# Rework of the GLA log-sigmoid gate: which engine reads the gate logits from PSUM, and the semaphores around it

A Trainium2 kernel in raw Bass, reviewed for correctness before it was run.

## The reference

~~~python
import jax, jax.numpy as jnp
from jax import lax
import numpy as np
D_MODEL = 1024
BATCH = 1
SEQ = 512
DEPTH = 2
N_MEM = 256
N_MIXERS = 2
N_GLA = (DEPTH + 1) // 2
N_CONV = DEPTH // 2
GLA_HEADS = 4
GLA_DK = 128
GLA_DV = 256
GLA_QK = GLA_HEADS * GLA_DK
GLA_V = GLA_HEADS * GLA_DV
GLA_GATE_RANK = 16
GLA_GATE_NORM = 16.0
GLA_CHUNK = 64
CONV_CH = D_MODEL
CONV_WIDTH = 31
MEM_HEADS = 4
MEM_DH = 128
MEM_W = MEM_HEADS * MEM_DH
D_FF = 2816
ALPHA = (2 * DEPTH) ** 0.25
BETA = (8 * DEPTH) ** -0.25
LN_EPS = 1e-5
RMS_EPS = 1e-6
GLA_IN = 2 * GLA_QK + 2 * GLA_V + GLA_GATE_RANK + MEM_W
GLA_OUT_IN = GLA_V + MEM_W
CONV_IN = 2 * CONV_CH + MEM_W
CONV_OUT_IN = CONV_CH + MEM_W
kernel_name = "hybrid_gla_conformer_deepnorm_memory"
def layer_norm(x, g, b):
    xf = x.astype(jnp.float32)
    mu = jnp.mean(xf, -1, keepdims=True)
    var = jnp.mean(jnp.square(xf - mu), -1, keepdims=True)
    return ((xf - mu) * lax.rsqrt(var + LN_EPS) * g + b).astype(x.dtype)
def swiglu(x, w_gu, w_down):
    a, b = jnp.split(x @ w_gu, 2, axis=-1)
    return (jax.nn.silu(a) * b) @ w_down
def mem_attention(qm, mem, w_kv):
    B, S, _ = qm.shape
    k, v = jnp.split(mem @ w_kv, 2, axis=-1)
    q = qm.reshape(B, S, MEM_HEADS, MEM_DH)
    k = k.reshape(B, -1, MEM_HEADS, MEM_DH)
    v = v.reshape(B, -1, MEM_HEADS, MEM_DH)
    s = jnp.einsum('bshd,bmhd->bhsm', q, k).astype(jnp.float32) * (MEM_DH ** -0.5)
    p = jax.nn.softmax(s, axis=-1).astype(v.dtype)
    o = jnp.einsum('bhsm,bmhd->bshd', p, v)
    return o.reshape(B, S, MEM_W)
def gla_mix(h, w_gate2, b_gate, g_onorm):
    B, S, _ = h.shape
    N, C = S // GLA_CHUNK, GLA_CHUNK
    splits = [GLA_QK, 2 * GLA_QK, 2 * GLA_QK + GLA_V, 2 * GLA_QK + 2 * GLA_V,
              2 * GLA_QK + 2 * GLA_V + GLA_GATE_RANK]
    q, k, v, r, a, qm = jnp.split(h, splits, axis=-1)
    f32 = jnp.float32
    lg = jax.nn.log_sigmoid((a @ w_gate2 + b_gate).astype(f32)) / GLA_GATE_NORM
    def chunks(t, d):
        return t.astype(f32).reshape(B, N, C, GLA_HEADS, d).transpose(1, 0, 3, 2, 4)
    qc = chunks(q, GLA_DK) * (GLA_DK ** -0.5)
    kc = chunks(k, GLA_DK)
    vc = chunks(v, GLA_DV)
    bcum = jnp.cumsum(chunks(lg, GLA_DK), axis=3)
    b_last = bcum[:, :, :, -1, :]
    qe = qc * jnp.exp(bcum)
    ke = kc * jnp.exp(-bcum)
    kd = kc * jnp.exp(b_last[:, :, :, None, :] - bcum)
    causal = jnp.tril(jnp.ones((C, C), dtype=bool))
    att = jnp.where(causal, jnp.einsum('nbhid,nbhjd->nbhij', qe, ke), 0.0)
    o_intra = jnp.einsum('nbhij,nbhje->nbhie', att, vc)
    def step(state, inp):
        qe_n, kd_n, v_n, bl_n = inp
        o = jnp.einsum('bhcd,bhde->bhce', qe_n, state)
        state = state * jnp.exp(bl_n)[..., None] + jnp.einsum('bhcd,bhce->bhde', kd_n, v_n)
        return state, o
    s0 = jnp.zeros((B, GLA_HEADS, GLA_DK, GLA_DV), f32)
    _, o_inter = lax.scan(step, s0, (qe, kd, vc, b_last))
    o = (o_intra + o_inter).transpose(1, 0, 3, 2, 4).reshape(B, S, GLA_HEADS, GLA_DV)
    o = o * lax.rsqrt(jnp.mean(jnp.square(o), -1, keepdims=True) + RMS_EPS) * g_onorm
    o = o.reshape(B, S, GLA_V) * jax.nn.silu(r.astype(f32))
    return o.astype(h.dtype), qm
def conv_mix(h, w_dw, b_dw, ln_g, ln_b):
    a, gt, qm = jnp.split(h, [CONV_CH, 2 * CONV_CH], axis=-1)
    u = a * jax.nn.sigmoid(gt)
    u = lax.conv_general_dilated(
        u, w_dw[:, None, :], window_strides=(1,), padding=[(CONV_WIDTH - 1, 0)],
        dimension_numbers=('NWC', 'WIO', 'NWC'), feature_group_count=CONV_CH) + b_dw
    u = jax.nn.silu(layer_norm(u, ln_g, ln_b))
    return u, qm
def setup_inputs(seed: int = 0) -> dict:
    key = jax.random.key(seed)
    ks = jax.random.split(key, 20)
    nrm = lambda k, shape, s: jax.random.normal(k, shape, jnp.float32) * s
    return {
        "x": nrm(ks[0], (BATCH, SEQ, D_MODEL), 1.0),
        "mem": nrm(ks[1], (BATCH, N_MEM, D_MODEL), 1.0),
        "ln_g": 1.0 + nrm(ks[2], (DEPTH, 3, D_MODEL), 0.01),
        "ln_b": nrm(ks[3], (DEPTH, 3, D_MODEL), 0.01),
        "ffn1_w_gu": nrm(ks[4], (DEPTH, D_MODEL, 2 * D_FF), D_MODEL ** -0.5),
        "ffn1_w_down": nrm(ks[5], (DEPTH, D_FF, D_MODEL), BETA * D_FF ** -0.5),
        "ffn2_w_gu": nrm(ks[6], (DEPTH, D_MODEL, 2 * D_FF), D_MODEL ** -0.5),
        "ffn2_w_down": nrm(ks[7], (DEPTH, D_FF, D_MODEL), BETA * D_FF ** -0.5),
        "mem_w_kv": nrm(ks[8], (DEPTH, D_MODEL, 2 * MEM_W), D_MODEL ** -0.5),
        "gla_w_in": nrm(ks[9], (N_GLA, D_MODEL, GLA_IN), D_MODEL ** -0.5),
        "gla_w_gate2": nrm(ks[10], (N_GLA, GLA_GATE_RANK, GLA_QK), GLA_GATE_RANK ** -0.5),
        "gla_b_gate": nrm(ks[11], (N_GLA, GLA_QK), 0.01),
        "gla_g_onorm": 1.0 + nrm(ks[12], (N_GLA, GLA_DV), 0.01),
        "gla_w_out": nrm(ks[13], (N_GLA, GLA_OUT_IN, D_MODEL), BETA * GLA_OUT_IN ** -0.5),
        "conv_w_in": nrm(ks[14], (N_CONV, D_MODEL, CONV_IN), D_MODEL ** -0.5),
        "conv_w_dw": nrm(ks[15], (N_CONV, CONV_WIDTH, CONV_CH), CONV_WIDTH ** -0.5),
        "conv_b_dw": nrm(ks[16], (N_CONV, CONV_CH), 0.01),
        "conv_ln_g": 1.0 + nrm(ks[17], (N_CONV, CONV_CH), 0.01),
        "conv_ln_b": nrm(ks[18], (N_CONV, CONV_CH), 0.01),
        "conv_w_out": nrm(ks[19], (N_CONV, CONV_OUT_IN, D_MODEL), BETA * CONV_OUT_IN ** -0.5),
    }
def reference(x, mem, ln_g, ln_b, ffn1_w_gu, ffn1_w_down, ffn2_w_gu, ffn2_w_down, mem_w_kv,
              gla_w_in, gla_w_gate2, gla_b_gate, gla_g_onorm, gla_w_out,
              conv_w_in, conv_w_dw, conv_b_dw, conv_ln_g, conv_ln_b, conv_w_out):
    for i in range(DEPTH):
        j = i // N_MIXERS
        x = layer_norm(ALPHA * x + 0.5 * swiglu(x, ffn1_w_gu[i], ffn1_w_down[i]), ln_g[i, 0], ln_b[i, 0])
        if i % N_MIXERS == 0:
            y, qm = gla_mix(x @ gla_w_in[j], gla_w_gate2[j], gla_b_gate[j], gla_g_onorm[j])
            w_out = gla_w_out[j]
        else:
            y, qm = conv_mix(x @ conv_w_in[j], conv_w_dw[j], conv_b_dw[j], conv_ln_g[j], conv_ln_b[j])
            w_out = conv_w_out[j]
        m = mem_attention(qm, mem, mem_w_kv[i])
        x = layer_norm(ALPHA * x + jnp.concatenate([y, m], axis=-1) @ w_out, ln_g[i, 1], ln_b[i, 1])
        x = layer_norm(ALPHA * x + 0.5 * swiglu(x, ffn2_w_gu[i], ffn2_w_down[i]), ln_g[i, 2], ln_b[i, 2])
    return x
_drawn_inputs = setup_inputs
def setup_inputs(seed=0):
    import zlib
    import numpy as np
    out = dict(_drawn_inputs(seed))
    spreads = {}
    factors = {'gla_w_gate2': 3.108,
     'gla_b_gate': 24.252,
     'gla_g_onorm': 55.629,
     'conv_b_dw': 8.0,
     'conv_ln_g': 53.668,
     'conv_ln_b': 54.165,
     'mem': 3.328,
     'mem_w_kv': 3.24}
    for name, (base, spread) in spreads.items():
        noise = np.random.default_rng([zlib.crc32(name.encode()), seed]).standard_normal(out[name].shape)
        drawn = base * np.exp(spread * noise) if base else spread * noise
        out[name] = __import__('jax').numpy.asarray(drawn.astype(out[name].dtype))
    for name, factor in factors.items():
        out[name] = (out[name] * factor).astype(out[name].dtype)
    return out
~~~

## The kernel before

This version failed with a data race:

~~~text
PsumBankConflict: PSUM bank conflict (core 0): Activation READ(bank6) and the earlier DVE READ(bank6) both use PSUM bank 6, partitions 0-31, and nothing orders them: the earlier instruction is DVE instruction #176 and engine Activation is only synchronized with DVE instructions through #173. Two engines may not access one 2048-byte PSUM bank within the same 32-partition quadrant at the same time, reads included and whether or not their bytes overlap (here partitions 0-127 on DVE and 0-127 on Activation): the bank is one single-ported RAM per partition and the hardware does not arbitrate. On trn2 the NEFF runs to completion and NRT reports TRAINIUM_NC_ERROR_TYPE_PSUM_COLLISION (NRT_EXEC_COMPLETED_WITH_ERR, code 1004), a colliding read can return corrupted data and a colliding Activation or DVE write is mostly dropped; measured for every pairing of a PE write, an Activation read or write and a DVE read or write in one block, clean across quadrants and across banks. Order the two with a semaphore wait, or put them on different banks. (neuron-cc's scheduler fences such pairs, in a pass concourse does not run; Tile serializes the accesses to each PSUM bank.)
[cut]
~~~

Parts that the change does not touch are left out, as marked.

~~~python
from contextlib import ExitStack
import concourse.bass as bass
from concourse import mybir
ALU = mybir.AluOpType
ACT = mybir.ActivationFunctionType
F32 = mybir.dt.float32
F32R = mybir.dt.float32r
I32 = mybir.dt.int32
AX_X = mybir.AxisListType.X
P = 128
SEQ = 512
D = 1024
DK = D // P
TB = SEQ // P
NMEM = 256
MB = NMEM // P
FF = 2816
FK = FF // P
HEADS = 4
DKH = 128
CHUNK = 64
NCH = SEQ // CHUNK
RANK = 16
WIDTH = 31
PAD = WIDTH - 1
DEPTH = 2
ALPHA = (2 * DEPTH) ** 0.25
LN_EPS = 1e-5
RMS_EPS = 1e-6
GATE_NORM = 16.0
MEM_SCALE = P ** -0.5
GLA_SCALE = DKH ** -0.5
OUT_K = 12
ALIGN = 112
ROW_G, ROW_B = 0, DEPTH * 3 * DK
ROW_BDW = 2 * ROW_B
ROW_CG, ROW_CB = ROW_BDW + DK, ROW_BDW + 2 * DK
ROW_GATE = ROW_BDW + 3 * DK
ROW_ONORM = ROW_GATE + HEADS
ROWS = ROW_ONORM + 2
KV_N = 0
N_FFN = FK + 16
FFN_N = [8, 70, 108, 168]
GLA_N, GLA_OUT_N = 46, 62
CONV_N, CONV_OUT_N = 146, 160
DIAG_N = CONV_N + 10
N_CHUNKS = 206
DOWN_K = [4, 4, 7, 7]
A_K, B_K = 4, 8
PE_C = 6
TAPS_K = [8, 8, 8, 7]
LN_FFN = [0, 2, 3, 6]
LN_GLA_OUT, LN_CONV, LN_CONV_OUT = 1, 4, 5
LN_ROW = {0: 0, 1: 1, 2: 2, 3: 3, 5: 4, 6: 5}
HALVED = [6, 6, 6, 6, DK, 6, 6]
UNIT = [0, 2, 4, 6, 8, 9, 11]
HALF = SEQ // 2
def before(counts):
    return [sum(counts[:i]) for i in range(len(counts))]
Y_BASE = before(HALVED)
ACC_BASE = before([d - 1 for d in HALVED])
HALF_BASE = before([2 * (DK - d) for d in HALVED])
EVEN_BASE = before([6, 6, 6, 6, 0, 6, 6])
DOWN_BANKS = [(6, 7), (0, 1), (2, 3), ((0, 1), (2, 3))]
OUT_BANKS = [(0, 1), (2, 3), (0, 1), ((2, 3), (4, 6))]
FIN_BANK = [0, 1, 4, 6]
# ... lines 67 to 74 left out
RES_BASE = [0, 8, 24, 32, 40, 40, 56]
RES_PER = {0: 1, 1: 2, 2: 1, 3: 1, 5: 2, 6: 1}
def build(nc, a, out):
    kv_dram = nc.dram_tensor("kv_scratch", (DEPTH, P, 2048), F32, kind="Internal").ap()
    with ExitStack() as ctx:
        def sem(name):
            return ctx.enter_context(nc.semaphore(name))
        def views(*specs):
            got = []
            with ExitStack() as part:
                for n, (name, shape, dt) in enumerate(specs):
                    got.append(part.enter_context(nc.sbuf_tensor(name, shape, dt)))
            return got
        def sb(name, shape, dt=F32):
            return ctx.enter_context(nc.sbuf_tensor(name, shape, dt))
# ... lines 90 to 135 left out
        Z_BANK = [6, 7, 5, 4]
        V_BANK = [4, 5, 0, 1, 4, 5, 6, 7]
        att_mask, reset, exp_a, exp_b, gate_t = usum, qsum, shift, delta, rstd
        att = [att0[:, :, :], sq[0].rearrange("p (b i) -> p b i", b=TB)]
        a_t = sq[1][0:2 * RANK, :]
        w_gate2 = act_out[0][0:2 * RANK, :]
        gate_exp = [shift, delta, act_out[1], sq[0]]
        uflat = u[:, :, :].rearrange("p k s -> p (k s)")
        kv_of = [uflat[:, 0:2048], kv_c[:, :]]
        pp_of = [uflat[:, 2048:4096], pp_c[:, :]]
        qm_of = [qm_g, qm_c]
        mo_hi_of, mo_lo_of = [mo_hi_g, mo_hi_c], [mo_lo_g, mo_lo_c]
        bank = [ctx.enter_context(nc.psum_tensor(f"bank{i}", [P, SEQ], F32)) for i in range(8)]
        spare_hi, spare_lo = xhi[:, :, HALF:SEQ], xlo[:, :, HALF:SEQ]
        def mean_at(ln):
            return bank[6][:, :] if HALVED[ln] == DK else bank[5][:, HALF:SEQ]
        rows_loaded, mem_loaded, x_loaded, consts, gate_w_loaded = (
            sem(n) for n in ("rows_loaded", "mem_loaded", "x_loaded", "consts", "gate_w_loaded"))
        raw_loaded = [sem("raw_loaded0"), sem("raw_loaded1")]
        hi_ready, lo_ready, w_used = sem("hi_ready"), sem("lo_ready"), sem("w_used")
        tr_done, tr_evac = sem("tr_done"), sem("tr_evac")
        mem_hi_ready, mem_ready = sem("mem_hi_ready"), sem("mem_ready")
        kv_evac, kvv_done, kvv_evac, kv_stored, kv_loaded = (
            sem(n) for n in ("kv_evac", "kvv_done", "kvv_evac", "kv_stored", "kv_loaded"))
        silu_done, mul_done, h_hi_done, h_done = (
            sem(n) for n in ("silu_done", "mul_done", "h_hi_done", "h_done"))
        y_even, y_evac, res_done, u0_ready, u_acc, q_acc, sq_done = (
            sem(n) for n in ("y_even", "y_evac", "res_done", "u0_ready", "u_acc", "q_acc", "sq_done"))
        shift_mm, shift_ready, stats_mm, stat_step, var_ready, rs_ready, rstd_diag, mean_mm, rstd_mm = (
            sem(n) for n in ("shift_mm", "shift_ready", "stats_mm", "stat_step", "var_ready",
                             "rs_ready", "rstd_diag", "mean_mm", "rstd_mm"))
        y_half, u_half, sq_half, q_half = (sem(n) for n in ("y_half", "u_half", "sq_half", "q_half"))
        centred, normed, affine_done, x_hi_ready, x_ready = (
            sem(n) for n in ("centred", "normed", "affine_done", "x_hi_ready", "x_ready"))
        gla_evac, z_mm, gate_act, gate_min, gate_chain, vt_mm, v_evac, exps, prods = (
            sem(n) for n in ("gla_evac", "z_mm", "gate_act", "gate_min", "gate_chain", "vt_mm", "v_evac",
                             "exps", "prods"))
        scores_mm, max_done, neg_max_done, p_exp, inv_done, p_norm, pt_mm, pt_evac, mo_mm, mo_hi_done, mo_done = (
            sem(n) for n in ("scores_mm", "max_done", "neg_max_done", "p_exp", "inv_done", "p_norm",
                             "pt_mm", "pt_evac", "mo_mm", "mo_hi_done", "mo_done"))
        kdt_mm, kdt_evac, att_mm, att_evac, ds_mm, state_done, o_mm, o_read, ss_done = (
            sem(n) for n in ("kdt_mm", "kdt_evac", "att_mm", "att_evac", "ds_mm", "state_done",
                             "o_mm", "o_read", "ss_done"))
        reset_done, att_clear = sem("reset_done"), sem("att_clear")
        rms_mm, rms_var, rms_rs, rms_diag, rms_bcast, y_scaled, y_ready, y_hi_done, y_done, gla_masks = (
            sem(n) for n in ("rms_mm", "rms_var", "rms_rs", "rms_diag", "rms_bcast", "y_scaled",
                             "y_ready", "y_hi_done", "y_done", "gla_masks"))
        conv_evac, glu_done, taps_done, conv_pad, tap_split, cin_hi_done, cin_done = (
            sem(n) for n in ("conv_evac", "glu_done", "taps_done", "conv_pad", "tap_split",
                             "cin_hi_done", "cin_done"))
        fin_mm, fin_act, fin_dve, out_stored = (sem(n) for n in ("fin_mm", "fin_act", "fin_dve", "out_stored"))
        block = ctx.enter_context(nc.Block())
        @block.sync
        def _(sp):
            def load(n, s, src, free=None):
                if not isinstance(n, int) or n >= 2:
                    sp.wait_ge(lo_ready, n - 1 if free is None else free)
                sp.dma_start(raw[:, s, 0:src.shape[1], 0:src.shape[2]], src).then_inc(raw_loaded[s], 16)
            def cols(w, c0, width=256):
                return w[:, :, bass.ds(c0, width)]
            def ffn(f):
                layer, which = divmod(f, 2)
                w_gu = a["ffn1_w_gu" if which == 0 else "ffn2_w_gu"][layer].rearrange("(k p) n -> p k n", p=P)
                w_dn = a["ffn1_w_down" if which == 0 else "ffn2_w_down"][layer].rearrange("(k p) n -> p k n", p=P)
                n0 = FFN_N[f]
                with sp.Fori(0, FK // 2) as i:
# ... lines 202 to 282 left out
        def _(pool):
            def split_lo(n, s, kc=8, width=256, after_dve=False):
# ... lines 285 to 287 left out
                nc.gpsimd.tensor_tensor(wlo[:, s, 0:kc, 0:width], raw[:, s, 0:kc, 0:width],
                                        whi[:, s, 0:kc, 0:width].bitcast(F32), ALU.subtract).then_inc(lo_ready, 1)
            def lo_of(base, ks, tok, lo, hi):
                for k in ks:
# ... lines 292 to 294 left out
                    nc.gpsimd.tensor_tensor(lo[:, k, tok], u[:, k, tok], hi[:, k, tok].bitcast(F32),
                                            ALU.subtract).then_inc(x_ready, 1)
            def rsqrt(ln, h):
                part = slice(blocks(ln, h)[0], blocks(ln, h)[-1] + 1)
# ... lines 299 to 311 left out
            for k in range(DK):
                pool.wait_ge(mem_hi_ready, 2 * k + 2)
                nc.gpsimd.tensor_tensor(mem_lo[:, k, :], kv_t[:, 0, k, :],
                                        mem_hi[:, k, :].bitcast(F32), ALU.subtract).then_inc(mem_ready, 1)
            lo_of(0, range(DK), slice(0, SEQ), xlo, xhi)
            pool.wait_ge(tap_split, 1)
            nc.gpsimd.tensor_tensor(w_tap_lo[:, :], w_dw[:, PE_C * WIDTH:DK * WIDTH], w_tap_hi[:, :].bitcast(F32),
                                    ALU.subtract).then_inc(tap_split, 1)
            norm(LN_FFN[0])
            nc.gpsimd.memset(att_mask, 1.0).then_inc(gla_masks, 1)
# ... lines 322 to 327 left out
            for s in range(2):
                pool.wait_ge(hi_ready, GLA_N + 2 + s + 1)
                pool.wait_ge(lo_ready, GLA_N + 2 + s)
                nc.gpsimd.tensor_tensor(whi[:, s, 0:4, RANK:2 * RANK], raw[:, s, 0:4, 0:RANK],
                                        whi[:, s, 0:4, 0:RANK].bitcast(F32), ALU.subtract).then_inc(lo_ready, 1)
            with pool.Fori(0, 5) as i:
                split_lo(GLA_N + 4 + 2 * i, 0)
# ... lines 335 to 356 left out
        def _(act):
# ... lines 358 to 436 left out
            def affine(ln, h, ks, hi, g_row, b_row, func=ACT.Identity):
# ... lines 438 to 441 left out
                for k in ks:
                    act.wait_ge(normed, done + k + 1)
                    nc.scalar.activation(u[:, k, tok], u[:, k, tok], func, scale=prm[:, g_row + k:g_row + k + 1],
                                         bias=prm[:, b_row + k:b_row + k + 1]).then_inc(affine_done, 1)
                    if k > ks[0] and hi is not None:
                        rounded(k - 1)
# ... lines 448 to 505 left out
            for n in range(8):
# ... lines 507 to 509 left out
                    if n == 0 and t == 0:
                        act.wait_ge(mem_ready, DK)
                    nc.scalar.copy(kv_t[:, n // 4, 2 * (n % 4) + t, :], bank[2 * (n % 2) + t][:, 0:NMEM]).then_inc(kv_evac, 1)
                if n < 2:
                    x_part(4 * n)
                if n == 2:
                    act.wait_ge(tr_done, 2 * DK + 1)
                    nc.scalar.copy(prm[:, :], bank[4][:, 0:ROWS]).then_inc(tr_evac, 1)
                    act.wait_ge(tr_done, 2 * DK + 2)
                    nc.scalar.copy(w_dw[:, :], bank[5][:, 0:DK * WIDTH]).then_inc(tr_evac, 1)
                    act.wait_ge(tr_evac, DK + 2)
                    nc.scalar.copy(w_tap_hi[:, :], w_dw[:, PE_C * WIDTH:DK * WIDTH]).then_inc(tap_split, 1)
            for j in range(4):
                act.wait_ge(kvv_done, j + 1)
                nc.scalar.copy(kv_v[:, j // 2, j % 2, :], bank[4 + j][:, :]).then_inc(kvv_evac, 1)
            act.wait_ge(kvv_evac, 4)
            for layer in range(DEPTH):
                act.dma_start(kv_dram[layer, :, 0:1024],
                              kv_t[:, layer, 0:4, :].rearrange("p h m -> p (h m)")).then_inc(kv_stored, 16)
                act.dma_start(kv_dram[layer, :, 1024:2048],
                              kv_v[:, layer, :, :].rearrange("p b e -> p (b e)")).then_inc(kv_stored, 16)
            ffn(0)
            t0, n0 = GLA_N // 2, GLA_N
            for r in range(2):
                act.dma_start(w_gate2[RANK * r:RANK * r + RANK, :], a["gla_w_gate2"][0]).then_inc(gate_w_loaded, 16)
            def step(j, kc=8, width=256):
                act.wait_ge(w_used, GLA_N + j + 1)
                split_hi(t0 + (j + 2) // 2, j % 2, kc, width)
            def gates():
                for h in range(HEADS):
                    act.wait_ge(z_mm, h + 1)
                    nc.scalar.activation(gate_exp[h], bank[Z_BANK[h]][:, :], ACT.Abs,
                                         bias=prm[:, ROW_GATE + h:ROW_GATE + h + 1]).then_inc(gate_act, 1)
                for h in range(HEADS):
                    act.wait_ge(gate_act, h + 1)
                    nc.scalar.activation(gate_exp[h], gate_exp[h], ACT.Exp, scale=-1.0).then_inc(gate_act, 1)
                for h in range(HEADS):
                    act.wait_ge(gate_act, HEADS + h + 1)
                    nc.scalar.activation(gate_exp[h], gate_exp[h], ACT.Ln, bias=1.0).then_inc(gate_act, 1)
            def decays(h):
                b_h = bk[:, h, :]
                if h:
                    act.wait_ge(prods, 4 * h)
                act.wait_ge(gate_chain, 2 * HEADS + 1)
                nc.scalar.activation(exp_a, b_h, ACT.Exp, scale=1.0 / GATE_NORM).then_inc(exps, 1)
                nc.scalar.activation(exp_b, b_h, ACT.Exp, scale=-1.0 / GATE_NORM).then_inc(exps, 1)
                nc.scalar.activation(exp_last[:, h, :], bk[:, h, CHUNK - 1:SEQ:CHUNK], ACT.Exp,
                                     scale=1.0 / GATE_NORM).then_inc(exps, 1)
                act.wait_ge(prods, 4 * h + 2)
                nc.scalar.activation(exp_a, gate_t, ACT.Exp, scale=1.0 / GATE_NORM).then_inc(exps, 1)
            def to_sbuf(dst, b):
                nc.scalar.copy(dst, bank[b][:, :]).then_inc(gla_evac, 1)
            step(0, 4, RANK)
            to_sbuf(qm_g[:, 0, :], 0)
            to_sbuf(qm_g[:, 1, :], 1)
            step(1, 4, RANK)
            to_sbuf(qm_g[:, 2, :], 2)
            to_sbuf(qm_g[:, 3, :], 3)
            step(2)
            act.wait_ge(w_used, GLA_N + 4)
            nc.scalar.copy(a_t, bank[4][0:2 * RANK, :]).then_inc(gla_evac, 1)
            step(3)
            gates()
# ... lines 573 to 589 left out
            for e in range(8):
                if e == 6:
                    mo_hi_copy(0, 3)
                act.wait_ge(vt_mm, e + 1)
                nc.scalar.copy(v_tok[:, :, e * P:(e + 1) * P],
                               bank[V_BANK[e]][:, :].rearrange("p (b e) -> p b e", b=TB)).then_inc(v_evac, 1)
            def kd_evac(h):
                act.wait_ge(kdt_mm, h + 1)
                nc.scalar.copy(bk[:, h, :], bank[4][:, :]).then_inc(kdt_evac, 1)
            kd_evac(0)
            for h in range(HEADS):
# ... lines 601 to 609 left out
            for j in range(4):
                step(12 + j, 8 if j < 2 else A_K)
                for t in range(2):
                    nc.scalar.activation(r_act[:, 2 * j + t, :], bank[2 * (j % 2) + t][:, :], ACT.Silu).then_inc(gla_evac, 1)
                for k in (range(0, 4) if j == 2 else range(4, 8) if j == 3 else ()):
                    if k == 6:
# ... lines 616 to 679 left out
            for t in range(2):
                c = PE_C + t
                nc.scalar.activation(u[:, c, :], bank[2 + t][:, :], ACT.Identity,
                                     bias=prm[:, ROW_BDW + c:ROW_BDW + c + 1]).then_inc(conv_evac, 1)
            mo_hi_copy(1, 3)
            squares(LN_CONV, 2)
# ... lines 686 to 707 left out
        def _(dve):
            def split_lo(n, s, kc=8, width=256):
# ... lines 710 to 712 left out
                nc.vector.tensor_tensor(wlo[:, s, 0:kc, 0:width], raw[:, s, 0:kc, 0:width],
                                        whi[:, s, 0:kc, 0:width].bitcast(F32), ALU.subtract).then_inc(lo_ready, 1)
            def ffn_pair(f, i, nxt=True):
                split_lo(FFN_N[f] + 2 * i + 2, 0, 8 if nxt else DOWN_K[0])
# ... lines 717 to 721 left out
                for t in range(2):
                    dve.wait_ge(h_hi_done, FK * f + 2 * i + t + 1)
                    nc.vector.tensor_tensor(h_lo[:, bass.ds(2 * i + t, 1), :], act_out[t].rearrange("p (a s) -> p a s", a=1),
                                            h_hi[:, bass.ds(2 * i + t, 1), :].bitcast(F32),
                                            ALU.subtract).then_inc(h_done, 1)
            def blk(x, d):
                return x[:, bass.ds(d, 1), :].rearrange("p a s -> p (a s)")
            def add_sum(ln, d):
                dve.wait_ge(y_evac, Y_BASE[ln] + d + 1)
                if isinstance(d, int) and d == 1:
                    dve.wait_ge(u0_ready, ln + 1)
                    nc.vector.tensor_tensor(usum, u[:, 0, :], u[:, 1, :], ALU.add).then_inc(u_acc, 1)
                else:
                    dve.wait_ge(u_acc, ACC_BASE[ln] + d - 1)
                    nc.vector.tensor_tensor(usum, usum, blk(u, d), ALU.add).then_inc(u_acc, 1)
            def add_square(ln, d, t):
                dve.wait_ge(sq_done, Y_BASE[ln] + d + 1)
                if isinstance(d, int) and d == 1:
                    nc.vector.tensor_tensor(qsum, sq[0], sq[1], ALU.add).then_inc(q_acc, 1)
                else:
                    dve.wait_ge(q_acc, ACC_BASE[ln] + d - 1)
                    nc.vector.tensor_tensor(qsum, qsum, sq[t], ALU.add).then_inc(q_acc, 1)
            def take_shift(ln):
                dve.wait_ge(y_evac, Y_BASE[ln] + 1)
                dve.wait_ge(shift_ready, ln + 1)
                nc.vector.tensor_tensor(u[:, 0, :], u[:, 0, :], shift, ALU.subtract).then_inc(u0_ready, 1)
            def scaled_x(ln, d):
                res = RES_BASE[ln] + RES_PER[ln] * d
# ... lines 750 to 752 left out
                else:
                    nc.vector.scalar_tensor_tensor(out=u[:, d, :], in0=src[:, d, :], scalar=ALPHA, in1=shift,
                                                   op0=ALU.mult, op1=ALU.subtract).then_inc(res_done, 1)
                if RES_PER[ln] == 2:
                    dve.wait_ge(res_done, res + 1)
                    nc.vector.scalar_tensor_tensor(out=u[:, d, :], in0=xhi[:, d, :].bitcast(F32), scalar=ALPHA,
                                                   in1=u[:, d, :], op0=ALU.mult, op1=ALU.add).then_inc(res_done, 1)
            def residual_pair(ln, p, n_used, coef, banks):
                for t in range(2):
# ... lines 762 to 770 left out
                    nc.vector.scalar_tensor_tensor(out=u[:, d, :], in0=bank[banks[t]][:, :], scalar=coef, in1=u[:, d, :],
                                                   op0=ALU.mult, op1=ALU.add).then_inc(y_evac, 1)
                    if d == 0:
                        take_shift(ln)
# ... lines 775 to 777 left out
            def half_block(ln, h, d, n_used, coef, banks):
# ... lines 779 to 784 left out
                nc.vector.scalar_tensor_tensor(out=u[:, d, tok], in0=bank[banks[h][d % 2]][:, tok], scalar=coef,
                                               in1=u[:, d, tok], op0=ALU.mult, op1=ALU.add).then_inc(y_half, 1)
                if d == HALVED[ln]:
                    dve.wait_ge(u_acc, ACC_BASE[ln] + HALVED[ln] - 1)
                else:
                    dve.wait_ge(u_half, no)
                dve.wait_ge(y_half, no + 1)
                nc.vector.tensor_tensor(usum[:, tok], usum[:, tok], u[:, d, tok], ALU.add).then_inc(u_half, 1)
            def half_square(ln, h, d):
                tok, no = tokens(ln, h), half_no(ln, h, d)
# ... lines 795 to 798 left out
                dve.wait_ge(sq_half, no + 1)
                nc.vector.tensor_tensor(qsum[:, tok], qsum[:, tok], sq[d % 2][:, tok], ALU.add).then_inc(q_half, 1)
            def norm_by_halves(ln, n_used, coef, banks, n):
                if n is not None:
# ... lines 803 to 817 left out
            def spare_split_lo(n):
                dve.wait_ge(hi_ready, n + 1)
                dve.wait_ge(lo_ready, n)
                nc.vector.tensor_tensor(spare_lo[:, 0:DOWN_K[2], :], raw[:, 0, 0:DOWN_K[2], :],
                                        spare_hi[:, 0:DOWN_K[2], :].bitcast(F32), ALU.subtract).then_inc(lo_ready, 1)
            def residual_ffn(f, ln, n0):
                for p in range(4):
# ... lines 825 to 846 left out
            def norm(ln, h):
# ... lines 848 to 856 left out
                nc.vector.tensor_tensor(var[:, part], mean_sq[:, c0 + nb:c0 + 2 * nb], sq_mean[:, part],
                                        ALU.subtract).then_inc(stat_step, 1)
                dve.wait_ge(stat_step, 3 * unit + 3)
                nc.vector.tensor_scalar(var[:, part], var[:, part], 0.0, LN_EPS, ALU.max, ALU.add).then_inc(var_ready, 1)
                def centre(k):
                    nc.vector.scalar_tensor_tensor(out=u[:, k, tok], in0=mean_at(ln), scalar=-1.0 / D, in1=u[:, k, tok],
                                                   op0=ALU.mult, op1=ALU.add).then_inc(centred, 1)
                def scale(k):
                    dve.wait_ge(centred, DK * unit + k + 1)
# ... lines 866 to 891 left out
            def normalise(m, h):
                g = HEADS * m + h
                probs = pp_of[m][:, 0:1024].rearrange("p (b m) -> p b m", b=TB)
                dve.wait_ge(p_exp, 4 * g + 4)
                nc.vector.reciprocal(inv_sum, row_sum).then_inc(inv_done, 1)
                dve.wait_ge(inv_done, g + 1)
                for b in range(TB):
                    nc.vector.tensor_scalar(probs[:, b, :], probs[:, b, :], inv_sum[:, b:b + 1], None,
                                            ALU.mult).then_inc(p_norm, 1)
            def probs_back(m, h):
                g = HEADS * m + h
                probs_t = pp_of[m][:, 1024:2048].rearrange("p (b s) -> p b s", b=MB)
                dve.wait_ge(pt_mm, 2 * g + 2)
                if g:
                    dve.wait_ge(mo_mm, g)
                nc.vector.tensor_copy(probs_t[:, 1, :], bank[7][:, :]).then_inc(pt_evac, 1)
            def mo_lo_part(m, h):
                dve.wait_ge(mo_hi_done, HEADS * m + h + 1)
                nc.vector.tensor_tensor(mo_lo_of[m][:, h, :], bank[7][:, :], mo_hi_of[m][:, h, :].bitcast(F32),
                                        ALU.subtract).then_inc(mo_done, 1)
            for n in range(10):
                split_lo(n, n % 2)
            ffn(0)
            dve.wait_ge(x_ready, x_base(LN_FFN[0]) + DK)
            nc.vector.memset(reset, 1.0).then_inc(reset_done, 1)
            dve.wait_ge(reset_done, 1)
            nc.vector.memset(reset[:, 0:SEQ:CHUNK], 0.0).then_inc(gate_chain, 1)
            def gates():
                for h in range(HEADS):
                    dve.wait_ge(z_mm, h + 1)
                    nc.vector.tensor_scalar(bk[:, h, :], bank[Z_BANK[h]][:, :], prm[:, ROW_GATE + h:ROW_GATE + h + 1], 0.0,
                                            ALU.add, ALU.min).then_inc(gate_min, 1)
                for h in range(HEADS):
                    dve.wait_ge(gate_min, h + 1)
                    dve.wait_ge(gate_act, 2 * HEADS + h + 1)
                    nc.vector.tensor_tensor(gate_t, bk[:, h, :], gate_exp[h], ALU.subtract).then_inc(gate_chain, 1)
                    dve.wait_ge(gate_chain, 2 * h + 2)
                    nc.vector.tensor_tensor_scan(bk[:, h, :], reset, gate_t, 0.0, ALU.mult, ALU.add).then_inc(gate_chain, 1)
            def decayed(h):
                dve.wait_ge(gate_chain, 2 * HEADS + 1)
                if h == 0:
                    dve.wait_ge(gla_evac, 5 + 8)
                else:
                    dve.wait_ge(exps, 4 * h)
                b_h = bk[:, h, :].rearrange("p (c s) -> p c s", s=CHUNK)
                nc.vector.tensor_tensor(gate_t.rearrange("p (c s) -> p c s", s=CHUNK),
                                        b_h[:, :, CHUNK - 1:CHUNK].to_broadcast([P, NCH, CHUNK]), b_h,
                                        ALU.subtract).then_inc(prods, 1)
                dve.wait_ge(exps, 4 * h + 1)
                nc.vector.scalar_tensor_tensor(out=qkv[:, h, :], in0=qkv[:, h, :], scalar=GLA_SCALE, in1=exp_a,
                                               op0=ALU.mult, op1=ALU.mult).then_inc(prods, 1)
                dve.wait_ge(exps, 4 * h + 2)
                nc.vector.tensor_tensor(ke[:, h, :], qkv[:, 4 + h, :], exp_b, ALU.mult).then_inc(prods, 1)
                dve.wait_ge(exps, 4 * h + 4)
                nc.vector.tensor_tensor(qkv[:, 4 + h, :], qkv[:, 4 + h, :], exp_a, ALU.mult).then_inc(prods, 1)
            gates()
            for h in range(HEADS):
                maxima(0, h)
                normalise(0, h)
                if h == 2:
                    decayed(1)
                elif h == 3:
                    decayed(3)
                probs_back(0, h)
                if h == 1:
                    decayed(0)
# ... lines 958 to 960 left out
            dve.wait_ge(gla_masks, 3)
            dve.wait_ge(vt_mm, 8)
            for t in range(2):
                nc.vector.memset(att[t], 0.0).then_inc(att_clear, 1)
# ... lines 965 to 972 left out
            for h in range(HEADS):
                s_h = states[:, h % 2, :, :]
                for c in range(7):
# ... lines 976 to 979 left out
                    if c == 0:
                        nc.vector.tensor_copy(s_h[:, 0, :], add).then_inc(state_done, 1)
                    else:
                        dve.wait_ge(state_done, 7 * h + c)
                        nc.vector.scalar_tensor_tensor(out=s_h[:, c, :], in0=s_h[:, c - 1, :],
                                                       scalar=exp_last[:, h, c:c + 1], in1=add,
                                                       op0=ALU.mult, op1=ALU.add).then_inc(state_done, 1)
                if h + 1 < HEADS:
                    mask_att(h + 1)
                dve.wait_ge(o_read, 4 * h + 4)
                nc.vector.tensor_tensor(ke[:, h, :], exp_a, exp_b, ALU.add).then_inc(ss_done, 1)
            dve.wait_ge(rms_mm, 1)
            nc.vector.tensor_scalar(rms_v, bank[4][:, 0:16], 1.0 / 256, RMS_EPS, ALU.mult, ALU.add).then_inc(rms_var, 1)
            dve.wait_ge(rms_rs, 1)
            for h in range(HEADS):
                diagonals(ke[:, h, :], rms_r[:, TB * h:TB * h + TB], rms_diag)
            for h in range(HEADS):
# ... lines 997 to 1001 left out
                for k in (2 * h, 2 * h + 1):
                    dve.wait_ge(y_scaled, k + 1)
                    dve.wait_ge(gla_evac, 21 + k + 1)
                    nc.vector.tensor_tensor(u[:, k, :], u[:, k, :], r_act[:, k, :], ALU.mult).then_inc(y_ready, 1)
                for k in (2 * h, 2 * h + 1):
                    dve.wait_ge(y_hi_done, k + 1)
                    nc.vector.tensor_tensor(y_lo[:, k, :], u[:, k, :], y_hi[:, k, :].bitcast(F32),
                                            ALU.subtract).then_inc(y_done, 1)
            split_lo(GLA_OUT_N + 2, 0)
            residual_out(LN_GLA_OUT, GLA_OUT_N)
# ... lines 1012 to 1018 left out
            def cin_lo_parts():
                for t in range(2):
                    dve.wait_ge(cin_hi_done, t + 1)
                    nc.vector.tensor_tensor(cin_lo[:, t, :], conv_in[:, PE_C + t, :], cin_hi[:, t, :].bitcast(F32),
                                            ALU.subtract).then_inc(cin_done, 1)
            def diag_lo(g):
                kc = TAPS_K[g]
# ... lines 1026 to 1035 left out
            def taps(i, between):
                dve.wait_ge(glu_done, (2, 4, 8)[i])
                for j in range(WIDTH):
                    for t in range(2):
# ... lines 1040 to 1042 left out
                        if j == 0:
                            nc.vector.tensor_scalar(u[:, c, :], src, w, prm[:, ROW_BDW + c:ROW_BDW + c + 1],
                                                    ALU.mult, ALU.add).then_inc(taps_done, 1)
                        else:
                            dve.wait_ge(taps_done, 2 * WIDTH * i + 2 * (j - 1) + t + 1)
                            nc.vector.scalar_tensor_tensor(out=u[:, c, :], in0=src, scalar=w, in1=u[:, c, :],
                                                           op0=ALU.mult, op1=ALU.add).then_inc(taps_done, 1)
                    for step, *which in between.get(j, ()):
                        step(*which)
            def take_out_shift(i):
                for t in range(2):
                    d = 2 * i + t
                    if d == 0:
                        take_shift(LN_CONV)
                        continue
                    nc.vector.tensor_tensor(u[:, d, :], u[:, d, :], shift, ALU.subtract).then_inc(y_evac, 1)
                    add_sum(LN_CONV, d)
            def add_squares(i):
# ... lines 1061 to 1100 left out
        def _(pe):
# ... lines 1102 to 1387 left out
                        for h in range(HEADS):
                            last = nc.tensor.transpose(bank[4 + 2 * layer + j][:, h * P:(h + 1) * P],
                                                       kv_t[:, layer, 4 + h, j * P:(j + 1) * P], ident[:, :])
                        last.then_inc(kvv_done, 1)
            pe.wait_ge(kv_evac, 14)
            ffn(0, kv_values)
            n0 = GLA_N
            def gate(h):
                nc.tensor.matmul(bank[Z_BANK[h]][:, :], w_gate2[:, h * P:(h + 1) * P], a_t, start=True, stop=True).then_inc(z_mm, 1)
            def qkv_chunk(j):
                pe.wait_ge(gla_evac, (2, 4)[j] if j < 2 else 5 + 2 * (j - 1))
                chunk(n0 + 4 + j, j % 2, (2 * (j % 2), 2 * (j % 2) + 1))
            def low_rank():
                for s in range(2):
                    pe.wait_ge(lo_ready, n0 + 2 + s + 1)
                    for k in range(4):
                        both = (whi[:, s, k, 0:2 * RANK], xhi[:, 4 * s + k, :], bank[4][0:2 * RANK, :])
                        low = (whi[:, s, k, 0:RANK], xlo[:, 4 * s + k, :], bank[4][0:RANK, :])
                        first = s == 0 and k == 0
                        for part in ((both, low) if first else (low, both)):
                            w, x, to = part
                            last = nc.tensor.matmul(to, w, x, start=(first and part is both),
                                                    stop=(s == 1 and k == 3 and part is both), skip_group_check=True)
                    last.then_inc(w_used, 1)
            first_chunks(LN_FFN[0], n0, (0, 1), (2, 3))
            low_rank()
            pe.wait_ge(gla_evac, 5)
            pe.wait_ge(gate_w_loaded, 32)
            for h in range(HEADS):
                gate(h)
            pe.wait_ge(gate_act, HEADS)
            pe.wait_ge(gate_min, HEADS)
            scores(0, 0)
            qkv_chunk(0)
            qkv_chunk(1)
            transposes(0, 0)
            qkv_chunk(2)
            outputs(0, 0)
            scores(0, 1)
            qkv_chunk(3)
            transposes(0, 1)
            qkv_chunk(4)
            outputs(0, 1)
            scores(0, 2)
            qkv_chunk(5)
            transposes(0, 2)
            qkv_chunk(6)
            outputs(0, 2)
            scores(0, 3)
            qkv_chunk(7)
            transposes(0, 3)
            pe.wait_ge(p_exp, 16)
            for e in range(8):
                pe.wait_ge(gla_evac, 5 + 8 + e + 1 if e < 2 else max(5 + 8 + e + 1, 19))
                if 4 <= e < 6:
                    pe.wait_ge(v_evac, e - 3)
                if e == 6:
                    outputs(0, 3)
                if e == 7:
                    pe.wait_ge(mo_done, 4)
                for b in range(TB):
                    last = nc.tensor.transpose(bank[V_BANK[e]][:, b * P:(b + 1) * P], qkv[:, 8 + e, b * P:(b + 1) * P], ident[:, :])
                last.then_inc(vt_mm, 1)
            def keys_and_att(h):
                pe.wait_ge(prods, 4 * h + 4)
                if h:
                    pe.wait_ge(kdt_evac, h)
# ... lines 1455 to 1463 left out
            def state_sums(h, chunks):
# ... lines 1465 to 1471 left out
                last.then_inc(ds_mm, 1)
            pe.wait_ge(v_evac, 8)
            keys_and_att(0)
            for h in range(HEADS):
# ... lines 1476 to 1496 left out
            for j in range(4):
                if j < 2:
                    pe.wait_ge(o_read, (12, 16)[j])
                else:
                    pe.wait_ge(gla_evac, 21 + 2 * (j - 1))
                chunk(n0 + 12 + j, j % 2, (2 * (j % 2), 2 * (j % 2) + 1))
                if j == 0:
# ... lines 1504 to 1513 left out
            for p in range(2):
                pe.wait_ge(gla_evac, 27 + 2 * p)
                out_a(LN_GLA_OUT, GLA_OUT_N, p, 0, mo_hi_g, mo_lo_g)
            for p in range(2):
# ... lines 1518 to 1600 left out
_INS = ["x", "mem", "ln_g", "ln_b", "ffn1_w_gu", "ffn1_w_down", "ffn2_w_gu", "ffn2_w_down", "mem_w_kv",
        "gla_w_in", "gla_w_gate2", "gla_b_gate", "gla_g_onorm", "gla_w_out",
        "conv_w_in", "conv_w_dw", "conv_b_dw", "conv_ln_g", "conv_ln_b", "conv_w_out"]
def kernel(**inputs):
# ... lines 1605 to 1610 left out
    for name in _INS:
        x = _np.ascontiguousarray(inputs[name])
        arrays[f"in_{name}_dram"] = x
        aps[name] = nc.dram_tensor(f"in_{name}_dram", x.shape, _mybir.dt.from_np(x.dtype), kind="ExternalInput").ap()
    out = nc.dram_tensor("out_0_dram", (1, SEQ, D), _mybir.dt.float32, kind="ExternalOutput").ap()
# ... lines 1616 to 1619 left out
~~~

## The change

The change gives each gate-logit PSUM bank a single reader. The Vector engine adds the bias and writes the logits to `bk`. The Scalar engine takes Abs, Exp and Ln from that SBUF copy, and the Vector engine folds the min with zero into the subtraction that forms `gate_t`. The semaphore `gate_min` becomes `gate_in`, and TensorE waits on it alone before it reuses the banks.

~~~diff
--- before.py
+++ after.py
@@ -166,10 +166,10 @@
                              "rs_ready", "rstd_diag", "mean_mm", "rstd_mm"))
         y_half, u_half, sq_half, q_half = (sem(n) for n in ("y_half", "u_half", "sq_half", "q_half"))
         centred, normed, affine_done, x_hi_ready, x_ready = (
             sem(n) for n in ("centred", "normed", "affine_done", "x_hi_ready", "x_ready"))
-        gla_evac, z_mm, gate_act, gate_min, gate_chain, vt_mm, v_evac, exps, prods = (
-            sem(n) for n in ("gla_evac", "z_mm", "gate_act", "gate_min", "gate_chain", "vt_mm", "v_evac",
+        gla_evac, z_mm, gate_act, gate_in, gate_chain, vt_mm, v_evac, exps, prods = (
+            sem(n) for n in ("gla_evac", "z_mm", "gate_act", "gate_in", "gate_chain", "vt_mm", "v_evac",
                              "exps", "prods"))
         scores_mm, max_done, neg_max_done, p_exp, inv_done, p_norm, pt_mm, pt_evac, mo_mm, mo_hi_done, mo_done = (
             sem(n) for n in ("scores_mm", "max_done", "neg_max_done", "p_exp", "inv_done", "p_norm",
                              "pt_mm", "pt_evac", "mo_mm", "mo_hi_done", "mo_done"))
@@ -536,11 +536,10 @@
                 act.wait_ge(w_used, GLA_N + j + 1)
                 split_hi(t0 + (j + 2) // 2, j % 2, kc, width)
             def gates():
                 for h in range(HEADS):
-                    act.wait_ge(z_mm, h + 1)
-                    nc.scalar.activation(gate_exp[h], bank[Z_BANK[h]][:, :], ACT.Abs,
-                                         bias=prm[:, ROW_GATE + h:ROW_GATE + h + 1]).then_inc(gate_act, 1)
+                    act.wait_ge(gate_in, h + 1)
+                    nc.scalar.activation(gate_exp[h], bk[:, h, :], ACT.Abs).then_inc(gate_act, 1)
                 for h in range(HEADS):
                     act.wait_ge(gate_act, h + 1)
                     nc.scalar.activation(gate_exp[h], gate_exp[h], ACT.Exp, scale=-1.0).then_inc(gate_act, 1)
                 for h in range(HEADS):
@@ -918,14 +917,15 @@
             nc.vector.memset(reset[:, 0:SEQ:CHUNK], 0.0).then_inc(gate_chain, 1)
             def gates():
                 for h in range(HEADS):
                     dve.wait_ge(z_mm, h + 1)
-                    nc.vector.tensor_scalar(bk[:, h, :], bank[Z_BANK[h]][:, :], prm[:, ROW_GATE + h:ROW_GATE + h + 1], 0.0,
-                                            ALU.add, ALU.min).then_inc(gate_min, 1)
+                    nc.vector.tensor_scalar(bk[:, h, :], bank[Z_BANK[h]][:, :], prm[:, ROW_GATE + h:ROW_GATE + h + 1], None,
+                                            ALU.add).then_inc(gate_in, 1)
                 for h in range(HEADS):
-                    dve.wait_ge(gate_min, h + 1)
+                    dve.wait_ge(gate_in, h + 1)
                     dve.wait_ge(gate_act, 2 * HEADS + h + 1)
-                    nc.vector.tensor_tensor(gate_t, bk[:, h, :], gate_exp[h], ALU.subtract).then_inc(gate_chain, 1)
+                    nc.vector.scalar_tensor_tensor(out=gate_t, in0=bk[:, h, :], scalar=0.0, in1=gate_exp[h],
+                                                   op0=ALU.min, op1=ALU.subtract).then_inc(gate_chain, 1)
                     dve.wait_ge(gate_chain, 2 * h + 2)
                     nc.vector.tensor_tensor_scan(bk[:, h, :], reset, gate_t, 0.0, ALU.mult, ALU.add).then_inc(gate_chain, 1)
             def decayed(h):
                 dve.wait_ge(gate_chain, 2 * HEADS + 1)
@@ -1414,10 +1414,9 @@
             pe.wait_ge(gla_evac, 5)
             pe.wait_ge(gate_w_loaded, 32)
             for h in range(HEADS):
                 gate(h)
-            pe.wait_ge(gate_act, HEADS)
-            pe.wait_ge(gate_min, HEADS)
+            pe.wait_ge(gate_in, HEADS)
             scores(0, 0)
             qkv_chunk(0)
             qkv_chunk(1)
             transposes(0, 0)
~~~

## The check

The check is the build for the chip, then a run in the instruction-level simulator with its race detector on. The run must end, and the outputs must be finite and agree with the reference within bounds. The ways it can end:

A. it passes
B. a data race: two accesses to the same memory (SBUF, PSUM or DRAM) that nothing orders, a PSUM bank conflict among them
C. a semaphore race: a wait that different increments can meet, or an increment or clear that is not ordered with a wait and can change what the wait sees
D. deadlock or hang: instructions wait on each other for ever, whether the build finds the cycle, the simulator stops, or the run times out
E. NaN or inf turns up in an output or on the way
F. wrong values: finite, but they differ from the reference by more than the check allows
G. a read of memory that was never written or still holds another tile's data, or an access out of bounds
H. the build refuses the kernel: no space, an operand or instruction that the hardware rules do not allow, or a check of the builder such as low-precision accumulation
I. the chip stops the program with an error

## The review, before the run

**PSUM banks of the logits (6, 7, 5, 4).** TensorE writes them in `gate(h)` and raises `z_mm`. The only reader is now the DVE `tensor_scalar` behind `dve.wait_ge(z_mm, h + 1)`. ACT reads `bk[:, h, :]` behind `act.wait_ge(gate_in, h + 1)`, so the reported read/read pair on bank 6 is gone for all four heads. The Trainium skill's PSUM page counts two reads from different engines as a collision, so moving one reader to SBUF is a real cure.

**The dropped TensorE wait on `gate_act`.** The question is whether it protected anything besides the Abs reads.
- ACT's earlier PSUM reads here are the four `qm_g` copies (banks 0 to 3) and the `a_t` copy (bank 4). They are `gla_evac` 1 to 5.
- TensorE still executes `pe.wait_ge(gla_evac, 5)` before the gates, and ACT issues in order, so everything ACT read before is covered.
- The four DVE reads are covered by `pe.wait_ge(gate_in, HEADS)`, so `scores(0, 0)` may overwrite any of banks 4 to 7.

**`bk`.** DVE writes the biased logits, ACT reads them in Abs, and DVE overwrites them in the scan.
- The RAW is `gate_in`.
- The WAR holds because DVE waits for `gate_act >= 2 * HEADS + h + 1`. That is Ln of head h, which follows Abs of head h on ACT.
- The DVE read of `bk` for `gate_t` has `gate_in`, and the scan waits on `gate_chain`.

**`gate_exp` (`shift`, `delta`, `act_out[1]`, `sq[0]`).** ACT used to start after `z_mm`. It now starts after a DVE instruction that itself waited on `z_mm`, so its ordering against earlier users is stronger. Later overwrites of `exp_a` and `exp_b` wait on `gate_chain` 9, after every DVE read of `gate_exp`.

**Counts.**
- `gate_in` gets four increments, all from DVE, against waits of 1 to 4.
- `gate_act` still gets 12: Exp waits 1 to 4, Ln waits 5 to 8, DVE waits 9 to 12.
- `gate_chain` is 1 from the memset, plus two per head, so 9. The scan waits 2, 4, 6, 8 and the consumers wait `2 * HEADS + 1`.
- Each of these semaphores has one incrementing engine.

**Deadlock.** TensorE raises `z_mm` after `gla_evac` 5, which ACT raises before `step(3)` and `gates()`. DVE needs only `z_mm` to raise all four `gate_in`; ACT then runs, and DVE resumes on `gate_act`. There is no cycle, and TensorE needs one wait fewer.

**`gate_t`.** It is reused from head to head on DVE, with the scan's read and the next write in order on one engine. This was the arrangement before.

**Operands.** `tensor_scalar(..., None, ALU.add)` has the same form as the call in `normalise`. `scalar_tensor_tensor` with an immediate scalar and `op1=ALU.subtract` has the form used in `scaled_x`. All operands are full-partition tiles that DVE already used. ACT without an explicit bias is already used for Exp.

**Numerics.** `min(x, 0) - ln(1 + exp(-|x|))` is log-sigmoid. Operand order is (in0 min 0) minus in1, which is right. The division by 16 remains in the scale of `decays`. Exp's argument is never positive, so nothing overflows here.

**Other banks read by both engines, where visible.**
- In `probs_back` DVE takes bank 7; the ACT half is not shown.
- `mo_lo_part` reads bank 7 after `mo_hi_done`, so it is ordered behind the ACT copy.
- The visible `kd_evac`, `v_tok` and `r_act` reads are on ACT alone.
- The residual reads are on DVE alone.
- The earlier run got through the first FFN, its norm and the memory projections without a report.

**Least trust.** The earlier run stopped at the gate, so for this version nothing shows the later code clean. The score maxima against the exponentials, the state sums, the convolution norm on bank 6 and the final evacuation by `fin_act` and `fin_dve` are partly left out. A second bank pair there is the likeliest failure. A leftover use of `gate_min` would stop the build, but the rename covers every place shown.

Chances: A 0.73, B 0.12, C 0.02, D 0.03, E 0.01, F 0.05, G 0.02, H 0.02, I 0.00

Forecast: A

## The result

The version failed with a data race.

~~~text
RaceCondition: Single-core race (core 0)
WRITE(scratch) without proper synchronization with prior op READ(scratch) which is DVE instruction #181, but this WRITE is only synchronized with DVE instructions through #180.
Prior Instruction I-3024 : DVE TensorScalarPtr wait:S[gate_chain]>=2 out=[dt.float32@bk_set:[[2048, 128], [1, 512]]] in=[dt.float32@scratch_set+512:[[4608, 128], [1, 512]], 0, dt.float32@scratch_set+2048:[[4608, 128], [1, 512]]] op0=AluOpType.mult reverse0=False op1=AluOpType.add reverse1=False apply_transpose=False is_tensor_scalar_addr=False is_scalar_tensor_tensor=True is_tensor_tensor_scan=True negate_second_output=False  update:S[gate_chain]++1
Current Instruction I-3027 : DVE TensorScalarPtr wait:S[gate_act]>=10 out=[dt.float32@scratch_set+2048:[[4608, 128], [1, 512]]] in=[dt.float32@bk_set+512:[[2048, 128], [1, 512]], 0, dt.float32@scratch_set+1536:[[4608, 128], [1, 512]]] op0=AluOpType.min reverse0=False op1=AluOpType.subtract reverse1=False apply_transpose=False is_tensor_scalar_addr=False is_scalar_tensor_tensor=True is_tensor_tensor_scan=False negate_second_output=False  update:S[gate_chain]++1
~~~

## The repair

A later version passed the same check. Against the failing version:

~~~diff
--- before.py
+++ after.py
@@ -917,22 +917,23 @@
             nc.vector.memset(reset[:, 0:SEQ:CHUNK], 0.0).then_inc(gate_chain, 1)
             def gates():
                 for h in range(HEADS):
                     dve.wait_ge(z_mm, h + 1)
                     nc.vector.tensor_scalar(bk[:, h, :], bank[Z_BANK[h]][:, :], prm[:, ROW_GATE + h:ROW_GATE + h + 1], None,
                                             ALU.add).then_inc(gate_in, 1)
                 for h in range(HEADS):
                     dve.wait_ge(gate_in, h + 1)
                     dve.wait_ge(gate_act, 2 * HEADS + h + 1)
-                    nc.vector.scalar_tensor_tensor(out=gate_t, in0=bk[:, h, :], scalar=0.0, in1=gate_exp[h],
+                    nc.vector.scalar_tensor_tensor(out=gate_exp[h], in0=bk[:, h, :], scalar=0.0, in1=gate_exp[h],
                                                    op0=ALU.min, op1=ALU.subtract).then_inc(gate_chain, 1)
                     dve.wait_ge(gate_chain, 2 * h + 2)
-                    nc.vector.tensor_tensor_scan(bk[:, h, :], reset, gate_t, 0.0, ALU.mult, ALU.add).then_inc(gate_chain, 1)
+                    nc.vector.tensor_tensor_scan(bk[:, h, :], reset, gate_exp[h], 0.0, ALU.mult, ALU.add).then_inc(gate_chain, 1)
+                dve.wait_ge(gate_chain, 2 * HEADS + 1)
             def decayed(h):
                 dve.wait_ge(gate_chain, 2 * HEADS + 1)
                 if h == 0:
                     dve.wait_ge(gla_evac, 5 + 8)
                 else:
                     dve.wait_ge(exps, 4 * h)
                 b_h = bk[:, h, :].rearrange("p (c s) -> p c s", s=CHUNK)
                 nc.vector.tensor_tensor(gate_t.rearrange("p (c s) -> p c s", s=CHUNK),
                                         b_h[:, :, CHUNK - 1:CHUNK].to_broadcast([P, NCH, CHUNK]), b_h,
~~~

## Why

**The fault.** In the DVE `gates()` all four heads share one buffer, `gate_t`. In each trip `scalar_tensor_tensor(out=gate_t, ...)` writes it and `tensor_tensor_scan(bk[:, h, :], reset, gate_t, ...)` reads it. The write waits on `gate_in` and on `gate_act`, and neither says that the previous head's scan has finished. No wait orders head h's scan before head h+1's write.

**Counting it out.**
- `gate_chain` stands at 1 after the memset of `reset`.
- Head 0's write makes it 2. Head 0's scan waits for `2 * h + 2` = 2 and makes it 3.
- Head 1's write waits for `gate_in` 2 and for `gate_act` 2 * 4 + 1 + 1 = 10. It should also need `gate_chain` 3, and no line asks for that.

The message matches. The prior instruction carries `wait:S[gate_chain]>=2`, so it is head 0's scan. The current one carries `wait:S[gate_act]>=10`, so it is head 1's write. The shared operand is `scratch_set+2048`, which is `gate_t`.

The earlier report calls the DVE read of bank 6 #176, and `Z_BANK[0]` is 6, so that is head 0's bias add. The four bias adds are then #176 to #179, head 0's write #180 and its scan #181. DVE has waited for #180 through the scan's own `dve.wait_ge(gate_chain, 2 * h + 2)`, and for nothing later. That gives "only synchronized with DVE instructions through #180".

**Old or new.** The change did not create the hazard. The version before wrote `gate_t` with `tensor_tensor` under equivalent waits. Its run stopped at the bank conflict on head 0's logits. The first `gate_t` write needs `gate_act` 9, which lies behind that Abs on ACT. Removing the conflict let the simulator reach the older fault.

**The repair.** Writing to `out=gate_exp[h]` and scanning from `gate_exp[h]` removes the shared buffer. Each head now has its own storage, so no head's write touches what an earlier scan reads. The write is in place, element for element, over a value whose Ln is covered by the `gate_act` wait. The scan keeps its wait for its own head's write. This is a cure: it removes the reuse.

The next writes shown to two of those buffers stay covered; the later uses of `act_out[1]` and `sq[0]` are only partly shown. `exp_a` and `exp_b` are `shift` and `delta`, and `decays` waits for `gate_chain` 9 before it writes them.

The added `dve.wait_ge(gate_chain, 2 * HEADS + 1)` does not act on the reported pair, because it stands after the whole loop. It makes later DVE work, and whatever waits on that work, follow the last scan. `decayed` already holds the same wait. Whether a DVE instruction before the first `decayed` call needed it is not settled. The repaired version passed with both changes together, and no run of either alone is shown.

A smaller alternative is to keep `gate_t` and add `dve.wait_ge(gate_chain, 2 * h + 1)` before its write (not run).

## On a chip

Not settled. The Trainium skill's VectorE page measures stale data for a read after a write on that engine with no semaphore and says the pipeline flush is not a visibility fence, but it gives no measurement for a write after a read, which is the case here. If the write did overtake the scan, head 0's cumulative sum would take in head 1's gate values and the output would be wrong with no error.

## The review in hindsight

The step that went wrong is "It is reused from head to head on DVE, with the scan's read and the next write in order on one engine. This was the arrangement before." It took program order on DVE as an ordering and an unproven older arrangement as evidence.

The code argued against the first assumption. Two lines down the scan waits on `gate_chain` for a write by its own engine, and `dve.wait_ge(reset_done, 1)` stands between two DVE memsets. This kernel orders DVE against DVE by semaphore, so each reuse of `gate_t` needed the same question: which wait shows that the previous scan is done? Head 1's write has `gate_in` 2 and `gate_act` 10, and neither is raised by the scan.

The second assumption fails on the earlier report. That run stopped at head 0's Abs, and the loop over `gate_t` comes after all the Abs and Exp work on ACT, so that run did not reach it. The review did see that code behind the stop was unproven, but it looked for that risk in later phases and in bank pairs. It gave B 0.12.

Its check of the logit banks and its semaphore counts hold against the result: this run got past the bank conflict and reported nothing on them.

## What to carry to other kernels

When a scratch buffer is reused from one loop trip to the next on a single engine, find the wait that proves the previous trip's reader has finished; the race detector did not accept program order on DVE. Waits on other engines' semaphores do not cover it unless what those engines had waited for, directly or through further waits, proves that reader finished. After a fix for a stopped run, treat everything beyond the old stopping point as never tested, including unchanged lines in the same function. A separate buffer per trip removes this reuse without another wait in the loop; the earlier and later users of each such buffer still have to be checked.
